# A change to a kernel

A Trainium2 kernel in Tile for eight cores. Each change is traced through the code before it is run; then its result is given, and at the end why.

## The inputs

From the reference program:

~~~python
D_MODEL = 2048
BATCH = 1
SEQ = 256
DEPTH = 2
CTX_LEN = 256
GRID_W = 64
D_MIX = D_MODEL
MLA_HEADS = 8
MLA_NOPE = 128
MLA_ROPE = 64
MLA_V = 128
MLA_W = MLA_HEADS * MLA_V
Q_LORA = 512
KV_LORA = 256
ROPE_THETA = 10000.0
Q_BLOCK = 128
SCALE = (MLA_NOPE + MLA_ROPE) ** -0.5
HY_W = D_MIX - MLA_W
CONV_W = 3
FILT_EMB = 33
FILT_HIDDEN = 64
FILT_TARGET = 1e-2
FILT_FAST_DECAY = 0.3
FILT_SLOW_DECAY = 1.5
EPS = 1e-6
OFF_Q = 0
OFF_KV = OFF_Q + Q_LORA
OFF_KR = OFF_KV + KV_LORA
OFF_GM = OFF_KR + MLA_ROPE
OFF_HY = OFF_GM + MLA_W
OFF_GH = OFF_HY + 3 * HY_W
N_IN = OFF_GH + HY_W
kernel_name = "hymba_mla_hyena_prefix_dit"
F32 = jnp.float32
_drawn_inputs = setup_float32
def setup_float32(seed: int = 0) -> dict:
    key = jax.random.key(0)
    ks = iter(jax.random.split(key, 32))
    def nrm(shape, s):
        return jax.random.normal(next(ks), shape, F32) * s
    def gain(shape):
        return 1.0 + nrm(shape, 0.05)
    return {
        "x": nrm((BATCH, SEQ, D_MODEL), 1.0),
        "c": nrm((BATCH, D_MODEL), 1.0),
        "ctx": nrm((BATCH, CTX_LEN, D_MODEL), 1.0),
        "c_ctx": nrm((D_MODEL,), 1.0),
        "ada_w": nrm((DEPTH, D_MODEL, 3 * D_MODEL), 0.5 * D_MODEL ** -0.5),
        "ada_b": nrm((DEPTH, 3 * D_MODEL), 0.01),
        "pre_g": gain((DEPTH, D_MODEL)),
        "w_in": nrm((DEPTH, D_MODEL, N_IN), D_MODEL ** -0.5),
        "q_norm_g": gain((DEPTH, Q_LORA)),
        "w_uq": nrm((DEPTH, Q_LORA, MLA_HEADS * (MLA_NOPE + MLA_ROPE)), Q_LORA ** -0.5),
        "kv_norm_g": gain((DEPTH, KV_LORA)),
        "w_ukv": nrm((DEPTH, KV_LORA, MLA_HEADS * (MLA_NOPE + MLA_V)), KV_LORA ** -0.5),
        "conv_w": nrm((DEPTH, CONV_W, 3 * HY_W), CONV_W ** -0.5),
        "conv_b": nrm((DEPTH, 3 * HY_W), 0.02),
        "filt_w1": nrm((DEPTH, FILT_EMB, FILT_HIDDEN), FILT_EMB ** -0.5),
        "filt_b1": nrm((DEPTH, FILT_HIDDEN), 0.1),
        "filt_freq": gain((DEPTH, FILT_HIDDEN)),
        "filt_w2": nrm((DEPTH, FILT_HIDDEN, FILT_HIDDEN), FILT_HIDDEN ** -0.5),
        "filt_b2": nrm((DEPTH, FILT_HIDDEN), 0.1),
        "filt_w3": nrm((DEPTH, FILT_HIDDEN, 2 * HY_W), FILT_HIDDEN ** -0.5),
        "hy_D": nrm((DEPTH, HY_W), 1.0),
        "grp_g_mla": gain((DEPTH, MLA_W)),
        "grp_g_hy": gain((DEPTH, HY_W)),
        "w_out": nrm((DEPTH, D_MIX, D_MODEL), D_MIX ** -0.5),
        "post_g": gain((DEPTH, D_MODEL)),
    }
def setup_float32(seed=0):
    import zlib
    import numpy as np
    out = dict(_drawn_inputs(seed))
    spreads = {}
    factors = {'ada_b': 2.745,
     'q_norm_g': 8.0,
     'kv_norm_g': 3.339,
     'conv_b': 5.001,
     'filt_freq': 3.584,
     'grp_g_mla': 3.481,
     'grp_g_hy': 4.139}
    for name, (base, spread) in spreads.items():
        noise = np.random.default_rng([zlib.crc32(name.encode()), seed]).standard_normal(out[name].shape)
        drawn = base * np.exp(spread * noise) if base else spread * noise
        out[name] = __import__('jax').numpy.asarray(drawn.astype(out[name].dtype))
    for name, factor in factors.items():
        out[name] = (out[name] * factor).astype(out[name].dtype)
    return out
def setup_inputs():
    return {k: jnp.asarray(v).astype(jnp.bfloat16) for k, v in setup_float32(0).items()}
~~~

## The kernel

This version passes the check below. Parts that the changes do not touch are left out, as marked.

~~~python
import math
import numpy as np
import ml_dtypes
from concourse import mybir
import concourse.bass as bass
BF = mybir.dt.bfloat16
F32 = mybir.dt.float32
ACTF = mybir.ActivationFunctionType
ALU = mybir.AluOpType
AX = mybir.AxisListType
ALL8 = ("core_a", "core_b", "hbm")
GROUPS = [list(range(8))]
# ... lines 13 to 21 left out
def _constants():
# ... lines 23 to 29 left out
    for r in range(8):
        for l in range(2):
            row = 28 + l * 4 + r if r < 4 else (36 + l * 2 + r - 4 if r < 6 else 43)
# ... lines 33 to 37 left out
    C, S = np.cos(ang), np.sin(ang)
# ... lines 39 to 43 left out
    row = np.repeat(np.arange(rows), 64)
# ... lines 45 to 54 left out
    L = 256
# ... lines 56 to 59 left out
    zT = z.T
# ... lines 61 to 67 left out
def kernel(tc, ins, outs):
# ... lines 69 to 73 left out
    z_d = nc.inline_tensor(z_np, name="const_z")
# ... lines 75 to 77 left out
    with ExitStack() as es:
        pool = es.enter_context(tc.sbuf_pool(name="one", bufs=1))
        wk = es.enter_context(tc.sbuf_pool(name="work", bufs=2))
        psp = es.enter_context(tc.psum_pool(name="ps", bufs=8))
        def ps(shape, dt=F32, name="ps"):
            return psp.tile(shape, dt, name=name, tag="ps")
        def T(shape, dt, name):
            return pool.tile(shape, dt, name=name)
        from contextlib import contextmanager
        class Exchange:
            def __init__(self, cc, dsts):
                self.cc, self.dsts, self.inc = cc, dsts, {}
            def send(self, i, src, **kw):
                self.inc[i] = self.cc.remote_dma_broadcast_einops(self.dsts[i], src, remote_sem=self.cc.sems[i], **kw)
            def wait(self, i):
                self.cc.wait_inc(self.cc.sems[i], self.inc[i], acquire=[self.dsts[i]])
        @contextmanager
        def exchange(dsts):
            with tc.collective(replica_groups=GROUPS, shared_outs=dsts, sems=len(dsts)) as cc:
                yield Exchange(cc, dsts)
        def coll(dst, src, **kw):
            with exchange([dst]) as ex:
                ex.send(0, src, **kw)
                ex.wait(0)
# ... lines 102 to 104 left out
        def bulk(out_ap, in_ap):
            d = sp.dma_start(out=out_ap, in_=in_ap)
            if len(chain) >= 4:
                tc.add_manual_dep(d.ins, chain[-4].ins.name, DEP, reason="throttle")
            if held:
                tc.add_manual_dep(d.ins, held.pop().ins.name, DEP, reason="behind an exchange")
            chain.append(d)
        def hold(ins):
            held[:] = [ins]
# ... lines 114 to 118 left out
        def load_ada(l, m, k):
            t = adat[l, m, k] = wk.tile([128, 8, 256], BF, name=f"ada{l}{m}{k}", tag="ada", bufs=8)
            v = ins["ada_w"][l].rearrange("(h k p) (m g) -> h m p k g", p=128, h=2, m=3)
            bulk(t[:], v[k, m][:, :, feat])
# ... lines 123 to 125 left out
        idn = idt[:]
        prm = T([64, 128], BF, "prm")
        nc.gpsimd.memset(prm[:], 1.0)
        zT = T([33, 256], F32, "zT")
        fw1 = T([33, 2, 64], BF, "fw1")
        fw2 = T([128, 64], BF, "fw2")
        crow = T([10, 256], BF, "crow")
        frow = T([3, 128], BF, "frow")
        xr = T([128, 4, 256], BF, "xr")
        for s, nm in enumerate(("x", "ctx")):
            nc.scalar.dma_start(out=xr[:, 2 * s:2 * s + 2, :], in_=ins[nm][0].rearrange("(t p) f -> p t f", p=128))
            cv = ins["c"][0] if s == 0 else ins["c_ctx"][:]
            nc.scalar.dma_start(out=cst[16 * s:16 * s + 16, :], in_=cv.rearrange("(k p) -> k p", p=128))
        load_ada(0, 1, 0)
        load_ada(0, 1, 1)
        sp.dma_start(out=crow[0:6, :], in_=ins["ada_b"].rearrange("l (m g) -> (l m) g", m=3)[:, feat])
        sp.dma_start(out=crow[6:8, :], in_=ins["pre_g"][:, feat])
        sp.dma_start(out=crow[8:10, :], in_=ins["post_g"][:, feat])
        xs = T([128, 4], F32, "xs")
        junk2 = T([128, 256], BF, "junk2")
        for t in range(2):
            nc.vector.scalar_tensor_tensor(junk2[:], xr[:, t, :], 1.0, xr[:, t, :], ALU.mult, ALU.mult, accum_out=xs[:, t:t + 1])
        junk3 = T([128, 256], BF, "junk3")
        for t in range(2, 4):
            last = nc.scalar.activation(junk3[:], xr[:, t, :], ACTF.Square, accum_out=xs[:, t:t + 1])
        hold(last)
        load_ada(0, 0, 0)
        load_ada(0, 0, 1)
        GCOL = {"lora": 0, "x0": 1856, "x1": 2880, "v": 3904, "gh": 4928, "gm": 832}
        win = {}
        def load_win(l, g, c):
            if c == 0:
                win[l, g] = pool.tile([128, 2, 8, 128], BF, name=f"win{l}{g}", tag=f"win{g}")
            v = ins["w_in"][l].rearrange("(h i c p) n -> c h p i n", p=128, h=2, c=2)
            bulk_cols = bass.ds(pid * 128 + GCOL[g], 128)
            for h in range(2):
                bulk(win[l, g][:, c, h * 4:(h + 1) * 4, :], v[c, h][:, :, bulk_cols])
        load_win(0, "lora", 0)
        load_win(0, "lora", 1)
# ... lines 165 to 169 left out
        def load_small(l):
            a = T([128, 4, 192], BF, f"wuq{l}")
            bulk(a[:], ins["w_uq"][l].rearrange("(k p) n -> p k n", p=128))
            b = T([128, 2, 256], BF, f"wukv{l}")
            bulk(b[:], ins["w_ukv"][l].rearrange("(k p) n -> p k n", p=128))
            wuq[l], wukv[l] = a, b
# ... lines 176 to 182 stand in the diff
        onest = T([128, 128], BF, "onest")
        nc.vector.memset(onest[:], 1.0)
        ones = onest[:]
        cd = T([128, 2688], BF, "cd")
        Fw = cd[:, 0:1024].rearrange("p (a b) -> p a b", a=2)
# ... lines 188 to 192 left out
        def rsq(dst, src, scale):
            m = wk.tile(list(dst.shape), F32, name="rsm", tag=f"rsm{dst.shape[1]}", bufs=3)
            nc.vector.tensor_scalar(m[:], src, scale, EPS, ALU.mult, ALU.add)
# ... lines 196 to 198 left out
        def rsq_act(dst, src, scale):
            m = wk.tile(list(dst.shape), F32, name="rsa", tag=f"rsa{dst.shape[1]}", bufs=3)
            nc.scalar.activation(m[:], src, ACTF.Sqrt, bias=epst[:], scale=scale)
            nc.vector.reciprocal(dst, m[:])
        def load_sqrt():
            m = wk.tile([128, 1], F32, name="rsl", tag="rsl")
            nc.scalar.activation(m[:], epst[:], ACTF.Sqrt)
        def act_copy(dst, src, **kw):
            nc.scalar.activation(dst, src, ACTF.Copy, **kw)
        FP = 520
        A, SH, G, hxg = {}, {}, {}, {}
        sT = T([128, 16, 2], BF, "sT")
        cpar = T([128, 2, 10], F32, "cpar")
        EVERY = dict(repeat="R p f -> S p R f")
        def warm(n):
            pt = ps([128, 512], name="pwarm")
            for _ in range(n):
                nc.tensor.matmul(pt[:], idn, xr[:, 0:2, :].rearrange("p a b -> p (a b)"), start=True, stop=True)
        def silu_c():
            cT = ps([128, 32], BF, "cT")
            nc.tensor.transpose(cT[:], cst[:], idn[0:32, 0:32])
            cth = T([128, 32], F32, "cth")
            nc.scalar.activation(cth[:], cT[:], ACTF.Tanh, scale=0.5)
            csil = T([128, 32], F32, "csil")
            nc.vector.scalar_tensor_tensor(csil[:], cth[:], 1.0, cT[:], ALU.add, ALU.mult)
            nc.vector.tensor_scalar(sT[:].rearrange("p k v -> p v k"), csil[:].rearrange("p (v k) -> p v k", v=2), 0.5, None, ALU.mult)
# ... lines 225 to 238 left out
        def ada_scale(l):
            t = A[l] = T([128, 2, 2], F32, f"A{l}")
            for b, pt in enumerate(ada_acc(l, 1)):
                nc.vector.tensor_scalar(t[:, b], pt[:], cpar[:, b, l * 3 + 1:l * 3 + 2], cpar[:, b, 6 + l:7 + l], ALU.add, ALU.mult)
# ... lines 243 to 250 left out
        def token_rows(r, nm):
            nt = r.shape[1]
            rb = wk.tile([128, nt], BF, name="rb" + nm, tag="rb", bufs=4)
            nc.vector.tensor_copy(rb[:], r)
            pt = ps([128, nt * 128], name="row" + nm)
            for t in range(nt):
                nc.tensor.matmul(pt[:, t * 128:(t + 1) * 128], rb[:, t:t + 1].to_broadcast([128, 128]), idn, start=True, stop=True)
            return pt
        def modulate(l, b, src):
            hl = wk.tile([128, 512], BF, name="hxl", tag="hxl")
            nc.vector.tensor_scalar(hl[:, 0:256], src[:, 0:256], A[l][:, b, 0:1], SH[l][:, b, 0:1], ALU.mult, ALU.add)
            modulate.last = nc.scalar.activation(hl[:, 256:512], src[:, 256:512], ACTF.Identity, bias=SH[l][:, b, 1:2], scale=A[l][:, b, 1:2])
            return hl[:]
# ... lines 264 to 303 left out
        def filt3():
            for l in range(2):
                for t in range(2):
# ... lines 307 to 311 left out
                    nc.vector.tensor_tensor(hs[:, t, l, :], hh[:, 0], hh[:, 1], ALU.add)
                    if t == 0:
                        nc.vector.tensor_tensor(hs[0:1, 0, l, :], hs[0:1, 0, l, :], hyd[:, l, :], ALU.add)
                    nc.vector.tensor_tensor(hd[:, t, l, :], hh[:, 0], hh[:, 1], ALU.subtract)
        def filt4():
            for f in range(4):
                pt = ps([128, 256])
                src = hs if f < 2 else hd
                for t in range(2):
                    nc.tensor.matmul(pt[:], Fw[:, t, f * 128:(f + 1) * 128], src[:, t].rearrange("p l c -> p (l c)"), start=(t == 0), stop=(t == 1))
                act_copy(kf[:, f].rearrange("p l c -> p (l c)"), pt[:], scale=1.0 / 256)
        prmT = T([128, 64], F32, "prmT")
        gg = T([128, 64], F32, "gg")
        lgain = T([128, 2], F32, "lgain")
        def params():
            pt = ps([128, 64], BF)
            nc.tensor.transpose(pt[:], prm[:], idn[0:64, 0:64])
            nc.vector.tensor_copy(prmT[:], pt[:])
            plg = ps([128, 2])
            nc.tensor.matmul(plg[:], prm[:], oh[:], start=True, stop=True)
            nc.vector.tensor_copy(lgain[:], plg[:])
            nc.vector.tensor_scalar(gg[:], prmT[:], 0.5, None, ALU.mult)
        class Layer:
# ... lines 335 to 339 left out
            def proj(self, g, c):
                n = 512 if g == "lora" else self.n
                if c == 0:
                    self.acc[g] = ps([128, n], name="p" + g)
                pt, w = self.acc[g], win[self.l, g]
                for kk in range(8):
                    nc.tensor.matmul(pt[:], w[:, c, kk, :], hxg[self.l, c][:, kk, 0:n],
                                     start=(c == 0 and kk == 0), stop=(c == 1 and kk == 7))
            def tok_sums(self, sq, nt):
                pt = ps([128, nt])
# ... lines 350 to 362 stand in the diff
            def conv(self, g):
                l, pt, m = self.l, self.acc[g], {"x0": 0, "x1": 1, "v": 2}[g]
                col = lambda j: prmT[:, l * 9 + j * 3 + m: l * 9 + j * 3 + m + 1]
                b = prmT[:, 18 + l * 3 + m: 19 + l * 3 + m]
                o = wk.tile([128, self.nseg, 256], BF, name=f"cv{g}", tag=f"cv{g}", bufs=1)
                pv = pt[:].rearrange("p (s t) -> p s t", t=256)
                nc.scalar.activation(o[:].rearrange("p s t -> p (s t)"), pt[:], ACTF.Identity, bias=b, scale=col(1))
                nc.vector.scalar_tensor_tensor(o[:, :, 1:256], pv[:, :, 0:255], col(0), o[:, :, 1:256], ALU.mult, ALU.add)
                nc.vector.scalar_tensor_tensor(o[:, :, 0:255], pv[:, :, 1:256], col(2), o[:, :, 0:255], ALU.mult, ALU.add)
                setattr(self, "c" + g, o)
            def mul_u(self):
                self.u = wk.tile([128, self.n], BF, name="u", tag="u", bufs=1)
                flat = lambda t: t[:].rearrange("p s t -> p (s t)")
                nc.vector.tensor_tensor(self.u[:], flat(self.cx1), flat(self.cv), ALU.mult)
            def u_transpose(self):
                put = ps([128, 2, self.nseg, 128], BF)
                for s in range(self.nseg):
                    for t in range(2):
                        nc.tensor.transpose(put[:, t, s, :], self.u[:, s * 256 + t * 128: s * 256 + (t + 1) * 128], idn)
                self.uT = wk.tile([128, 2, self.nseg, 128], BF, name="uT", tag="uT", bufs=1)
                nc.vector.tensor_copy(self.uT[:], put[:])
            def u_freq(self):
                self.U = wk.tile([128, 4, self.nseg, 128], BF, name="U", tag="U", bufs=1)
                for half in range(2):
                    pU = ps([128, 2, self.nseg, 128])
# ... lines 388 to 392 left out
                    act_copy(self.U[:, half * 2: half * 2 + 2], pU[:])
            def freq_mul(self):
# ... lines 395 to 405 left out
                nc.vector.tensor_tensor(Y[:, 2:4], Y[:, 2:4], tm2[:], ALU.add)
                self.Y = Y
            def y_time(self):
                self.py = ps([128, self.n], name="py")
                for s in range(self.nseg):
                    for f in range(4):
                        nc.tensor.matmul(self.py[:, s * 256:(s + 1) * 256], self.Y[:, f, s, :], Iv[:, f, :], start=(f == 0), stop=(f == 3))
            def gate(self, g):
                pt = self.acc[g]
                th = wk.tile([128, self.n], BF, name="th", tag="th")
                nc.scalar.activation(th[:], pt[:], ACTF.Tanh, scale=0.5)
                sg = wk.tile([128, self.n], BF, name="s" + g, tag="s" + g, bufs=1)
                nc.vector.scalar_tensor_tensor(sg[:], th[:], 1.0, pt[:], ALU.add, ALU.mult)
                setattr(self, "s" + g, sg)
# ... lines 420 to 425 stand in the diff
                self.sent = nc.vector.tensor_copy(y[:, n:n + 2 * nt].bitcast(F32), pt[:])
                return y[:, 0:n + 2 * nt].bitcast(F32)
            def branch_tiles(self, nm):
                y = wk.tile([128, FP], BF, name="y" + nm, tag="y" + nm, bufs=1)
                sq = wk.tile([128, self.n], BF, name="q" + nm, tag="sq")
                return y, sq
            def branch_dst(self, nm):
                t = pool.tile([128, 8, FP], BF, name="yg" + nm, tag={"h": "ygh", "m": "lg"}[nm])
                setattr(self, "g" + nm, t)
                return t[:, :, 0:self.n + self.n // 64].bitcast(F32)
            def branch_rstd(self, nm):
                n, nt = self.n, self.n // 128
                st = getattr(self, "g" + nm)[:, :, n:n + 2 * nt].bitcast(F32).rearrange("p r t -> p t r")
                m = wk.tile([128, nt], F32, name=f"sm{nm}", tag=f"sm{nm}", bufs=1)
                nc.vector.tensor_reduce(m[:], st, AX.X, ALU.add)
# ... lines 441 to 453 stand in the diff
                cs = slice(s * 256, (s + 1) * 256)
# ... lines 455 to 465 stand in the diff
                pz = ps([128, 256], name="pz" + nm)
                for r in range(8):
                    nc.tensor.matmul(pz[:], g[:, r, t * 128:(t + 1) * 128], w[:, r, :], start=(r == 0), stop=(r == 7))
                return pz
            def q_proj(self):
                l, n, lg = self.l, self.n, self.lg
                pqn = ps([128, n], name="pqn")
                for k in range(4):
                    nc.tensor.matmul(pqn[:], wuq[l][:, k, 0:128], lg[:, k, 0:n], start=(k == 0), stop=(k == 3))
                pqr = ps([64, n], name="pqr")
# ... lines 476 to 479 left out
                act_copy(self.qr[:], pqr[:])
                act_copy(self.qn[:], pqn[:])
            def stat_rstd(self, src, nt, width, nm):
                m = wk.tile([128, nt], F32, name=f"sm{nm}", tag=f"sm{nm}", bufs=1)
                nc.vector.tensor_reduce(m[:], src, AX.X, ALU.add)
                r = wk.tile([128, nt], F32, name=f"sr{nm}", tag=f"sr{nm}", bufs=1)
                rsq(r[:], m[:], 1.0 / width)
                return r
            def lora_stats(self):
                st = self.lg[:, :, 512:520].bitcast(F32).rearrange("p r t -> p t r")
                self.rkv = self.stat_rstd(st[:, :, 4:6], 4, 256, "kv")
                self.rq = self.stat_rstd(st[:, :, 0:4], 4, 512, "q")
            def kv_rows(self):
                prk = token_rows(self.rkv[:], "k")
                nc.vector.tensor_scalar(self.rq[:], self.rq[:], SCALE, None, ALU.mult)
                self.rkr = wk.tile([128, 512], BF, name="rkr", tag="row", bufs=2)
                act_copy(self.rkr[:], prk[:])
            def rope(self, dst, src):
                pr = ps([64, 256])
# ... lines 499 to 502 left out
                nc.vector.tensor_tensor(dst, dst, rs[:], ALU.add)
            def rope_k(self):
                lg = self.lg
                self.kr = wk.tile([64, 512], BF, name="kr", tag="kr", bufs=1)
                act_copy(self.kr[:, 256:512], lg[0:64, 6, 256:512])
                self.rope(self.kr[:, 0:256], lg[0:64, 6, 0:256])
            def rope_q(self):
                self.rope(self.qr[:, 0:256], self.qr[:, 0:256])
            def kv_proj(self):
# ... lines 512 to 519 left out
            def kv_scale(self):
                self.kn = wk.tile([128, 512], BF, name="kn", tag="kn", bufs=1)
                nc.vector.tensor_tensor(self.kn[:], self.pkn[:], self.rkr[:], ALU.mult)
                self.vv = wk.tile([128, 4, 128], BF, name="vv", tag="vv", bufs=1)
                for t in range(4):
                    act_copy(self.vv[:, t, :], self.pvv[:, t, :], scale=self.rkv[:, t:t + 1])
            def scores(self, s):
                k0, nk = (0, 512) if s == 0 else (256, 256)
                res = []
                for qt in range(2):
                    qs = slice(s * 256 + qt * 128, s * 256 + (qt + 1) * 128)
                    rc = self.rq[:, s * 2 + qt:s * 2 + qt + 1]
                    pss = ps([128, nk])
# ... lines 533 to 539 left out
                    nc.scalar.activation(pe[:, 0:nk], pss[:], ACTF.Exp, bias=mx[:], scale=rc, accum_out=sm[:])
                    res.append((pe, sm))
                return res
            def softmax_div(self, res):
                dgs = []
                for pe, sm in res:
                    nc.vector.reciprocal(sm[:], sm[:])
                    dg = wk.tile([128, 128], BF, name="dg", tag="dg", bufs=4)
                    nc.vector.tensor_scalar(dg[:], idn, sm[:], None, ALU.mult)
                    dgs.append(dg)
                return dgs
            def attend(self, s, res, dgs, meanwhile=None):
# ... lines 552 to 554 left out
                self.po = ps([128, 256], name="po")
                pT = wk.tile([128, 4, 256], BF, name="pT", tag="pT", bufs=1)
                for kp in range(nk // 256):
                    ptt = ps([128, 2, 256])
# ... lines 559 to 564 left out
                    else:
                        act_copy(pT[:, 2:4, :], ptt[:])
                for kt in range(nk // 128):
                    nc.tensor.matmul(self.po[:], self.vv[:, k0 // 128 + kt, :], pT[:, kt, :], start=(kt == 0), stop=(kt == nk // 128 - 1))
        def accum_sq(dst, src):
            junk = wk.tile([128, 512], BF, name="junk", tag="junk", bufs=1)
            nc.scalar.activation(junk[:, 0:src.shape[1]], src, ACTF.Square, accum_out=dst)
        E = mybir.EngineType
# ... lines 573 to 589 stand in the diff
            nc.vector.tensor_reduce(S0[:], xsg[:].rearrange("p r t -> p t r"), AX.X, ALU.add)
            rsq_act(rx0[:], S0[:], 1.0 / 2048)
            ada_scale(0)
            xn = wk.tile([128, 4, 256], BF, name="xn", tag="U", bufs=1)
            for t in range(4):
                if t < 2:
                    nc.vector.tensor_scalar(xn[:, t, :], xr[:, t, :], rx0[:, t:t + 1], None, ALU.mult)
                else:
                    act_copy(xn[:, t, :], xr[:, t, :], scale=rx0[:, t:t + 1])
            phx = [ps([128, 512], BF, name="phx") for b in range(2)]
            for b in range(2):
                for t in range(4):
                    nc.tensor.transpose(phx[b][:, t * 128:(t + 1) * 128], xn[:, t, b * 128:(b + 1) * 128], idn)
            ada_shift(0)
            for b in range(2):
                hl = wk.tile([128, 512], BF, name="hxl", tag="hxl")
                for v in range(2):
                    vs = slice(v * 256, v * 256 + 256)
                    if b == 0:
                        nc.vector.tensor_scalar(hl[:, vs], phx[b][:, vs], A[0][:, b, v:v + 1], SH[0][:, b, v:v + 1], ALU.mult, ALU.add)
                    else:
                        last = nc.scalar.activation(hl[:, vs], phx[b][:, vs], ACTF.Identity, bias=SH[0][:, b, v:v + 1], scale=A[0][:, b, v:v + 1])
                ex.send(1 + b, hl[:], **EVERY)
            hold(last)
            load_win(0, "x1", 0)
            cw_v = ins["conv_w"].rearrange("l j (m c) -> (l j m) c", m=3)
            cb_v = ins["conv_b"].rearrange("l (m c) -> (l m) c", m=3)
            sp.dma_start(out=prm[0:18, :], in_=cw_v[:, mine])
            sp.dma_start(out=prm[18:24, :], in_=cb_v[:, mine])
            sp.dma_start(out=prm[24:26, :], in_=ins["grp_g_mla"][:, mine])
            sp.dma_start(out=prm[26:28, :], in_=ins["grp_g_hy"][:, mine])
            sp.dma_start(out=prm[28:36, :], in_=ins["q_norm_g"].rearrange("l (k p) -> (l k) p", p=128))
            sp.dma_start(out=prm[36:40, :], in_=ins["kv_norm_g"].rearrange("l (k p) -> (l k) p", p=128))
            sp.dma_start(out=oh[:], in_=oh_d[bass.ds(pid * 64, 64), :])
            w3v = ins["filt_w3"].rearrange("l k (b c) -> (l k) b c", b=2)
            sp.dma_start(out=fw3[:], in_=w3v[:, :, mine])
# ... lines 626 to 645 stand in the diff
                    nc.tensor.transpose(pt[:, t * 128:(t + 1) * 128], xr[:, t, b * 128:(b + 1) * 128], idn)
                act_copy(xT[:, b, :], pt[:])
            filt_prep()
            filt1()
            warm(6)
            L0, L1 = Layer(0), Layer(1)
            L = L0
            ex.wait(1)
# ... lines 654 to 748 stand in the diff
        pst = ps([128, 4, 3])
        for t in range(4):
            ts, sg = slice(t * 128, (t + 1) * 128), t // 2
            for b in range(2):
                nc.tensor.matmul(pst[:, t, 2:3], xzs[b][:, ts], gb[:, b, sg:sg + 1], start=(b == 0), stop=(b == 1))
            for b in range(2):
                nc.tensor.matmul(pst[:, t, 0:2], zqs[b][:, ts], gst[:, b, sg, :], start=(b == 0), stop=(b == 1))
# ... lines 756 to 877 stand in the diff
        fg = [pool.tile([128, 8, 256], BF, name="fg", tag=f"fg{t}") for t in range(2)]
        rp1 = T([128, 2], F32, "rp1")
        s1 = T([128, 2], F32, "s1")
        with exchange([szg[:], fg[0][:], fg[1][:]]) as ex:
            ex.send(0, sz[:], **EVERY)
            for t in range(2):
                nc.vector.tensor_tensor(g[:, t, :], z[:, t, :], G1[:], ALU.mult)
            ex.wait(0)
            nc.vector.tensor_reduce(s1[:], szg[:].rearrange("p r t -> p t r"), AX.X, ALU.add)
            rsq_act(rp1[:], s1[:], 1.0 / 2048)
            for t in range(2):
                nc.vector.scalar_tensor_tensor(fin[:, t, :], g[:, t, :], rp1[:, t:t + 1], x1r[:, t, :], ALU.mult, ALU.add)
                ex.send(1 + t, fin[:, t, :], **EVERY)
            for t in range(2):
                ex.wait(1 + t)
# ... lines 893 to 896 left out
~~~

## The check

Each version is built for the chip and then run in the instruction-level simulator with its race detector on. The run must end, and the outputs must be finite and agree with the reference within bounds. A version can fail by a data race, a semaphore race, a deadlock, NaN or inf, wrong values, a read of memory that it has not written, or a refusal by the build. The simulator fills memory that was never written with NaN and refuses most reads of bytes that still belong to an earlier tile. Tile gives a tile its slot at its first write; tiles of one tag take their slots in the order in which the code first writes them, while other ready work may be reordered; a deadlock over slots is found when the kernel is built. The race detector takes semaphore waits and drains, with what follows from them, as order. Queue order serves between TensorE's matmuls and transposes, except in the row-tile case below; on another engine it does not order a compute instruction's write after an earlier compute instruction's read, whatever the distance. It also counts as data races, when nothing orders them, two engines on one PSUM bank and 32-partition quadrant, reads included; two matmuls from different row tiles of one tiling mode into one bank and quadrant; and two Pool instructions in which different Q7 cores both read or both write the same 16 partitions, the cores being counted from each operand's start partition. A wait on an engine's compute instruction covers its earlier compute instructions. Most reads of SBUF or PSUM bytes last written under another tensor's name are refused, padding included.

## Change 1, to the kernel above

~~~diff
--- before.py
+++ after.py
@@ -176,7 +176,7 @@
         def load_wout(l):
             t = pool.tile([128, 2, 8, 256], BF, name=f"wout{l}", tag=f"wout{l}")
             v = ins["w_out"][l].rearrange("(g h i p) n -> g h p i n", g=2, h=2, p=128)
-            for g in (1, 0):
+            for g in range(2):
                 for h in range(2):
                     bulk(t[:, g, h * 4:(h + 1) * 4, :], v[g, h][:, :, feat])
             wout[l] = t
@@ -350,13 +350,16 @@
                 for t in range(nt):
                     nc.tensor.matmul(pt[:, t:t + 1], sq[:, t * 128:(t + 1) * 128], ones[:, 0:1], start=True, stop=True)
                 return pt
-            def lora_send(self):
+            def lora_prep(self):
                 l, pl = self.l, self.acc["lora"]
                 lst = wk.tile([128, FP], BF, name="lst", tag="lst", bufs=1)
                 lsq = wk.tile([128, 512], BF, name="lsq", tag="sq")
                 nc.scalar.activation(lsq[:], pl[:], ACTF.Square)
                 nc.vector.tensor_scalar(lst[:, 0:512], pl[:], lgain[:, l:l + 1], None, ALU.mult)
-                pt = self.tok_sums(lsq, 4)
+                self.lst, self.lsq = lst, lsq
+            def lora_send(self):
+                lst = self.lst
+                pt = self.tok_sums(self.lsq, 4)
                 nc.vector.tensor_copy(lst[:, 512:520].bitcast(F32), pt[:])
                 self.lg = pool.tile([128, 8, FP], BF, name="lg", tag="lg")
                 coll(self.lg[:].bitcast(F32), lst[:].bitcast(F32), repeat="R p f -> S p R f")
@@ -420,6 +423,8 @@
             def branch_seg(self, y, sq, src, sg, gcol, cs, own):
                 nc.scalar.activation(sq[:, cs], src[:, own], ACTF.Square)
                 nc.vector.scalar_tensor_tensor(y[:, cs], src[:, own], gg[:, gcol:gcol + 1], sg[:, cs], ALU.mult, ALU.mult)
+            def hy_sums(self):
+                self.branch_sums(*self.ht)
             def branch_sums(self, y, sq):
                 n, nt = self.n, self.n // 128
                 pt = self.tok_sums(sq, nt)
@@ -441,13 +446,15 @@
                 r = wk.tile([128, nt], F32, name=f"sr{nm}", tag=f"sr{nm}", bufs=1)
                 rsq_act(r[:], m[:], 1.0 / 1024)
                 return r
+            def hy_raw(self):
+                self.yh = wk.tile([128, self.n], BF, name="yr", tag="yr", bufs=1)
+                nc.vector.tensor_tensor(self.yh[:], self.py[:], self.cx0[:].rearrange("p s t -> p (s t)"), ALU.mult)
+                self.ht = self.branch_tiles("h")
+                nc.scalar.activation(self.ht[1][:], self.yh[:], ACTF.Square)
             def hy_rows(self):
-                yh = wk.tile([128, self.n], BF, name="yr", tag="yr", bufs=1)
-                nc.vector.tensor_tensor(yh[:], self.py[:], self.cx0[:].rearrange("p s t -> p (s t)"), ALU.mult)
-                y, sq = self.branch_tiles("h")
-                whole = slice(0, self.n)
-                self.branch_seg(y, sq, yh, self.sgh, 26 + self.l, whole, whole)
-                return self.branch_sums(y, sq)
+                y, n, l = self.ht[0], self.n, self.l
+                self.sent = nc.vector.scalar_tensor_tensor(y[:, 0:n], self.yh[:], gg[:, 26 + l:27 + l], self.sgh[:], ALU.mult, ALU.mult)
+                return y[:, 0:n + n // 64].bitcast(F32)
             def mla_seg(self, s):
                 if s == 0:
                     self.mt = self.branch_tiles("m")
@@ -455,11 +462,11 @@
                 self.branch_seg(*self.mt, self.po, self.sgm, 24 + self.l, cs, slice(0, 256))
             def mla_rows(self):
                 return self.branch_sums(*self.mt)
-            def out_cols(self, nm, b):
+            def out_cols(self, nm, b, cs=slice(0, 512)):
                 g, w = getattr(self, "g" + nm), wout[self.l][:, 1 if nm == "h" else 0]
-                pz = ps([128, self.n], name="pz" + nm)
+                pz = ps([128, cs.stop - cs.start], name="pz" + nm)
                 for r in range(8):
-                    nc.tensor.matmul(pz[:], w[:, r, b * 128:(b + 1) * 128], g[:, r, 0:self.n], start=(r == 0), stop=(r == 7))
+                    nc.tensor.matmul(pz[:], w[:, r, b * 128:(b + 1) * 128], g[:, r, cs], start=(r == 0), stop=(r == 7))
                 return pz
             def out_toks(self, nm, t):
                 g, w = getattr(self, "g" + nm), wout[self.l][:, 1 if nm == "h" else 0]
@@ -573,17 +580,17 @@
         order = tc.manual_schedule(engines={E.PE, E.DVE, E.Activation, E.Pool})
         es.enter_context(order)
         for i, nm in enumerate(("filt_b1", "filt_b2", "filt_freq")):
-            nc.gpsimd.dma_start(out=frow[i:i + 1, :], in_=ins[nm].rearrange("(o l) h -> o (l h)", o=1))
-        nc.gpsimd.dma_start(out=zT[:], in_=z_d[:])
-        nc.gpsimd.dma_start(out=fw1[:], in_=ins["filt_w1"].rearrange("l k h -> k l h"))
-        nc.gpsimd.dma_start(out=fw2[:], in_=ins["filt_w2"].rearrange("l k h -> (l k) h"))
-        silu_c()
+            silu_c()
         load_sqrt()
         xsg = T([128, 8, 4], F32, "xsg")
         S0 = T([128, 4], F32, "S0")
         rx0 = T([128, 4], F32, "rx0")
         xT = T([128, 2, 512], BF, "xT")
         with exchange([xsg[:], hx_dst(0, 0), hx_dst(0, 1)]) as ex:
+            nc.gpsimd.dma_start(out=frow[i:i + 1, :], in_=ins[nm].rearrange("(o l) h -> o (l h)", o=1))
+            nc.gpsimd.dma_start(out=zT[:], in_=z_d[:])
+            nc.gpsimd.dma_start(out=fw1[:], in_=ins["filt_w1"].rearrange("l k h -> k l h"))
+            nc.gpsimd.dma_start(out=fw2[:], in_=ins["filt_w2"].rearrange("l k h -> (l k) h"))
             ex.send(0, xs[:], **EVERY)
             col_params()
             ex.wait(0)
@@ -626,20 +633,23 @@
             sp.dma_start(out=dec[:].rearrange("p a b c -> p (a b c)"), in_=dd_d[mine, :])
             sp.dma_start(out=hyd[:], in_=ins["hy_D"].rearrange("(o l) c -> o l c", o=1)[:, :, mine])
             load_win(0, "x1", 1)
-            for g in ("v", "x0"):
+            for g in ("v", "gm"):
                 for c in range(2):
                     load_win(0, g, c)
             for i in range(3):
                 w = (1024, 1024, 640)[i]
                 bulk(cd[:, i * 1024:i * 1024 + w], cd_d[:, i * 1024:i * 1024 + w])
             load_small(0)
-            for c in range(2):
-                load_win(0, "gh", c)
-            for c in range(2):
-                load_win(0, "gm", c)
+            for g in ("x0", "gh"):
+                for c in range(2):
+                    load_win(0, g, c)
+            load_wout(0)
             for k in range(2):
                 load_ada(0, 2, k)
-            load_wout(0)
+            for k in range(2):
+                load_ada(1, 1, k)
+            for k in range(2):
+                load_ada(1, 0, k)
             for b in range(2):
                 pt = ps([128, 512], BF)
                 for t in range(4):
@@ -654,95 +664,116 @@
             L.proj("lora", 0)
             filt_prep2()
             filt2()
-            params()
             ex.wait(2)
             L.proj("lora", 1)
-        L.lora_send()
-        L.proj("x1", 0)
-        filt3()
-        L.proj("x1", 1)
-        L.conv("x1")
-        L.proj("v", 0)
-        L.proj("v", 1)
-        L.conv("v")
-        L.mul_u()
-        L.proj("x0", 0)
-        filt4()
-        L.lora_stats()
-        L.proj("x0", 1)
-        L.u_transpose()
-        L.u_freq()
-        L.q_proj()
-        L.kv_proj()
-        L.kv_rows()
-        L.freq_mul()
-        L.proj("gh", 0)
-        L.conv("x0")
-        L.kv_scale()
-        L.rope_q()
-        L.rope_k()
-        L.proj("gh", 1)
-        L.gate("gh")
-        L.y_time()
-        r0 = L.scores(0)
-        with exchange([L.branch_dst("h")]) as ex:
+            params()
+        def body(L):
+            first = L.l == 0
+            L.lora_prep()
+            L.proj("x1", 0)
+            L.lora_send()
+            L.proj("x1", 1)
+            L.conv("x1")
+            if first:
+                filt3()
+            L.proj("v", 0)
+            L.proj("v", 1)
+            L.conv("v")
+            L.mul_u()
             L.proj("gm", 0)
-            ex.send(0, L.hy_rows(), **EVERY)
-            hold(L.sent)
-            for k in range(2):
-                load_ada(1, 1, k)
-            load_win(1, "lora", 0)
-            r1 = L.scores(1)
-            d0 = L.softmax_div(r0)
             L.proj("gm", 1)
-            d1 = L.softmax_div(r1)
-            L.attend(0, r0, d0)
             L.gate("gm")
-            L.attend(1, r1, d1, L.mla_seg)
-            L.mla_seg(1)
-            ex.wait(0)
-        with exchange([L.branch_dst("m")]) as ex:
+            L.lora_stats()
+            L.q_proj()
+            L.kv_proj()
+            L.kv_rows()
+            L.rope_q()
+            L.rope_k()
+            L.kv_scale()
+            L.u_transpose()
+            L.u_freq()
+            if first:
+                filt4()
+            r = [L.scores(0)]
+            L.proj("x0", 0)
+            L.freq_mul()
+            if first:
+                r.append(L.scores(1))
+            L.proj("x0", 1)
+            L.conv("x0")
+            d = [L.softmax_div(q) for q in r]
+            return r, d
+        def branches(L, ex, r, d, mid):
+            L.attend(0, r[0], d[0])
+            L.y_time()
+            L.mla_seg(0)
+            if L.l == 0:
+                L.attend(1, r[1], d[1])
+                L.mla_seg(1)
+            L.proj("gh", 0)
             ex.send(0, L.mla_rows(), **EVERY)
             hold(L.sent)
-            for k in range(2):
-                load_ada(1, 0, k)
-            load_win(1, "lora", 1)
+            mid()
+            L.hy_raw()
+            L.proj("gh", 1)
+            L.hy_sums()
+            L.gate("gh")
+            ex.send(1, L.hy_rows(), **EVERY)
+            hold(L.sent)
+        L = L0
+        r, d = body(L)
+        def more():
+            for c in range(2):
+                load_win(1, "lora", c)
+        with exchange([L.branch_dst("m"), L.branch_dst("h")]) as ex:
+            branches(L, ex, r, d, more)
             load_win(1, "x1", 0)
+            load_win(1, "x1", 1)
+            load_win(1, "v", 0)
+            load_sqrt()
+            ex.wait(0)
+            rm = L.branch_rstd("m")
+            pz = [L.out_cols("m", 0)]
+            prm_ = token_rows(rm[:], "m")
+            rmr = wk.tile([128, 512], BF, name="rmr", tag="row", bufs=2)
+            act_copy(rmr[:], prm_[:])
+            pz.append(L.out_cols("m", 1))
             ada_gate(0)
+            ada_scale(1)
+            zm = []
+            for b in range(2):
+                t = wk.tile([128, 512], BF, name="zm", tag="zh", bufs=2)
+                nc.vector.tensor_tensor(t[:], pz[b][:], rmr[:], ALU.mult)
+                zm.append(t)
             gst = T([128, 2, 2, 2], BF, "gst")
             nc.vector.memset(gst[:], 1.0)
             nc.vector.tensor_tensor(gst[:, :, :, 1], G[0][:], G[0][:], ALU.mult)
             gb = T([128, 2, 2], BF, "gb")
             nc.vector.tensor_copy(gb[:], G[0][:])
-            load_sqrt()
-            rh = L.branch_rstd("h")
-            zh = []
-            pz = [L.out_cols("h", 0)]
-            prh = token_rows(rh[:], "h")
-            rhr = wk.tile([128, 512], BF, name="rhr", tag="row", bufs=2)
-            act_copy(rhr[:], prh[:])
-            pz.append(L.out_cols("h", 1))
-            for b in range(2):
-                t = wk.tile([128, 512], BF, name="zh", tag="zh", bufs=2)
-                nc.vector.tensor_tensor(t[:], pz[b][:], rhr[:], ALU.mult)
-                zh.append(t)
-            ada_scale(1)
-            ex.wait(0)
-        rm = L.branch_rstd("m")
-        zs, zqs, xzs, zgs = [], [], [], []
+            ag = T([128, 2, 2], F32, "ag")
+            nc.vector.tensor_tensor(ag[:], A[1][:], G[0][:], ALU.mult)
+            ax = T([128, 2, 512], BF, "ax")
+            for b in range(2):
+                for v in range(2):
+                    vs = slice(v * 256, v * 256 + 256)
+                    act_copy(ax[:, b, vs], xT[:, b, vs], scale=A[1][:, b, v:v + 1])
+            ex.wait(1)
+        rh = L.branch_rstd("h")
+        zs, zqs, xzs = [], [], []
         for b in range(2):
-            pz = L.out_cols("m", b)
-            if b == 0:
-                prm_ = token_rows(rm[:], "m")
-                rmr = wk.tile([128, 512], BF, name="rmr", tag="row", bufs=2)
-                act_copy(rmr[:], prm_[:])
             z = wk.tile([128, 512], BF, name="z", tag="z", bufs=2)
-            nc.vector.tensor_tensor(z[:], pz[:], rmr[:], ALU.mult)
-            nc.vector.tensor_tensor(z[:], z[:], zh[b][:], ALU.add)
             zq = wk.tile([128, 512], BF, name="zq", tag="zq", bufs=2)
-            nc.scalar.activation(zq[:], z[:], ACTF.Square)
             xz = wk.tile([128, 512], BF, name="xz", tag="xz", bufs=2)
-            nc.vector.tensor_tensor(xz[:], z[:], xT[:, b, :], ALU.mult)
+            for cs in ((slice(0, 512),), (slice(0, 256), slice(256, 512)))[b]:
+                pz = L.out_cols("h", b, cs)
+                if b == 0:
+                    prh = token_rows(rh[:], "h")
+                    rhr = wk.tile([128, 512], BF, name="rhr", tag="row", bufs=2)
+                    act_copy(rhr[:], prh[:])
+                nc.vector.tensor_tensor(z[:, cs], pz[:], rhr[:, cs], ALU.mult)
+                nc.vector.tensor_tensor(z[:, cs], z[:, cs], zm[b][:, cs], ALU.add)
+                nc.scalar.activation(zq[:, cs], z[:, cs], ACTF.Square)
+                nc.vector.tensor_tensor(xz[:, cs], z[:, cs], xT[:, b, cs], ALU.mult)
             zs.append(z)
             zqs.append(zq)
             xzs.append(xz)
@@ -756,122 +787,96 @@
         st_ = T([128, 12], F32, "st")
         sent = nc.vector.tensor_copy(st_[:], pst[:].rearrange("p t q -> p (t q)"))
         stg = T([128, 8, 12], F32, "stg")
-        x1T = T([128, 2, 512], BF, "x1T")
+        x1r = T([128, 2, 256], BF, "x1r")
         with exchange([stg[:], hx_dst(1, 0), hx_dst(1, 1)]) as ex:
             ex.send(0, st_[:], **EVERY)
             hold(sent)
-            load_win(1, "x1", 1)
-            load_win(1, "v", 0)
-            for b in range(2):
-                g = wk.tile([128, 512], BF, name="zg", tag="zg", bufs=2)
-                nc.vector.tensor_scalar(g[:, 0:256], zs[b][:, 0:256], G[0][:, b, 0:1], None, ALU.mult)
-                act_copy(g[:, 256:512], zs[b][:, 256:512], scale=G[0][:, b, 1:2])
-                zgs.append(g)
+            load_win(1, "v", 1)
+            load_win(1, "gm", 0)
+            az = T([128, 2, 512], BF, "az")
+            for b in range(2):
+                nc.vector.tensor_scalar(az[:, b, 0:256], zs[b][:, 0:256], ag[:, b, 0:1], None, ALU.mult)
+                act_copy(az[:, b, 256:512], zs[b][:, 256:512], scale=ag[:, b, 1:2])
             ada_shift(1)
             ex.wait(0)
             sr = T([128, 4, 3], F32, "sr")
             nc.vector.tensor_reduce(sr[:].rearrange("p t q -> p (t q)"), stg[:].rearrange("p r q -> p q r"), AX.X, ALU.add)
             rp = T([128, 4], F32, "rp")
             rsq_act(rp[:], sr[:, :, 0], 1.0 / 2048)
-            prp = token_rows(rp[:], "p")
             t2 = T([128, 4], F32, "t2")
             nc.vector.tensor_tensor(t2[:], sr[:, :, 1], rp[:], ALU.mult)
             nc.vector.scalar_tensor_tensor(t2[:], sr[:, :, 2], 2.0, t2[:], ALU.mult, ALU.add)
             nc.vector.tensor_tensor(t2[:], t2[:], rp[:], ALU.mult)
             nc.vector.tensor_tensor(t2[:], t2[:], S0[:], ALU.add)
-            rx1 = T([128, 4], F32, "rx1")
-            rsq_act(rx1[:], t2[:], 1.0 / 2048)
-            prx = token_rows(rx1[:], "x")
-            rpr = wk.tile([128, 512], BF, name="rpr", tag="row", bufs=2)
-            act_copy(rpr[:], prp[:])
+            rx1 = T([128, 2, 4], F32, "rx1")
+            rsq_act(rx1[:, 0], t2[:], 1.0 / 2048)
+            nc.vector.tensor_tensor(rx1[:, 1], rx1[:, 0], rp[:], ALU.mult)
+            prx = token_rows(rx1[:, 0], "x")
+            prz = token_rows(rx1[:, 1], "z")
+            rxr = wk.tile([128, 512], BF, name="rxr", tag="row", bufs=2)
+            act_copy(rxr[:], prx[:])
+            rzr = wk.tile([128, 512], BF, name="rzr", tag="row", bufs=2)
+            act_copy(rzr[:], prz[:])
             for b in range(2):
                 u = wk.tile([128, 512], BF, name="zr", tag="zh", bufs=2)
-                nc.vector.tensor_tensor(u[:], zgs[b][:], rpr[:], ALU.mult)
-                nc.vector.tensor_tensor(x1T[:, b, :], u[:], xT[:, b, :], ALU.add)
-                v = wk.tile([128, 512], BF, name="xv", tag="z", bufs=2)
-                sent = nc.vector.tensor_tensor(v[:], x1T[:, b, :], prx[:], ALU.mult)
-                ex.send(1 + b, modulate(1, b, v), **EVERY)
-            hold(sent)
-            load_win(1, "v", 1)
-            for c in range(2):
-                load_win(1, "gh", c)
+                nc.vector.tensor_tensor(u[:], ax[:, b], rxr[:], ALU.mult)
+                v = wk.tile([128, 512], BF, name="xv", tag="zq", bufs=2)
+                nc.vector.tensor_tensor(v[:], az[:, b], (prz if b == 0 else rzr)[:], ALU.mult)
+                nc.vector.tensor_tensor(v[:], v[:], u[:], ALU.add)
+                hl = wk.tile([128, 512], BF, name="hxl", tag="hxl")
+                last = nc.vector.tensor_scalar(hl[:, 0:256], v[:, 0:256], SH[1][:, b, 0:1], None, ALU.add)
+                nc.scalar.activation(hl[:, 256:512], v[:, 256:512], ACTF.Identity, bias=SH[1][:, b, 1:2])
+                ex.send(1 + b, hl[:], **EVERY)
+            hold(last)
+            load_win(1, "gm", 1)
             load_small(1)
-            for g in ("x0", "gm"):
+            for g in ("x0", "gh"):
                 for c in range(2):
                     load_win(1, g, c)
-            load_wout(1)
             for k in range(2):
                 load_ada(1, 2, k)
-            for b in range(2):
-                ex.wait(1 + b)
-        L = L1
-        L.proj("lora", 0)
-        L.proj("x1", 0)
-        L.proj("v", 0)
-        L.proj("lora", 1)
-        L.lora_send()
-        L.proj("x1", 1)
-        L.conv("x1")
-        L.proj("v", 1)
-        L.conv("v")
-        L.mul_u()
-        L.proj("gh", 0)
-        L.proj("gh", 1)
-        L.lora_stats()
-        L.q_proj()
-        L.kv_proj()
-        L.u_transpose()
-        L.u_freq()
-        L.kv_rows()
-        L.rope_q()
-        L.rope_k()
-        L.gate("gh")
-        L.kv_scale()
-        L.proj("x0", 0)
-        L.freq_mul()
-        r0 = L.scores(0)
-        L.proj("x0", 1)
-        L.y_time()
-        L.conv("x0")
-        L.proj("gm", 0)
-        with exchange([L.branch_dst("h")]) as ex:
-            d0 = L.softmax_div(r0)
-            L.proj("gm", 1)
-            L.gate("gm")
-            ex.send(0, L.hy_rows(), **EVERY)
-            L.attend(0, r0, d0)
-            L.mla_seg(0)
-            ex.wait(0)
-        x1r = T([128, 2, 256], BF, "x1r")
+            load_wout(1)
+            L = L1
+            prz2 = ps([128, 2, 256], BF)
+            for b in range(2):
+                g = wk.tile([128, 256], BF, name="zg", tag="zg", bufs=2)
+                nc.vector.tensor_scalar(g[:], zs[b][:, 0:256], G[0][:, b, 0:1], None, ALU.mult)
+                for t in range(2):
+                    nc.tensor.transpose(prz2[:, t, b * 128:(b + 1) * 128], g[:, t * 128:(t + 1) * 128], idn)
+            for t in range(2):
+                nc.vector.scalar_tensor_tensor(x1r[:, t, :], prz2[:, t, :], rp[:, t:t + 1], xr[:, t, :], ALU.mult, ALU.add)
+            warm(8)
+            ex.wait(1)
+            L.proj("lora", 0)
+            ex.wait(2)
+            L.proj("lora", 1)
+        r, d = body(L)
         G1 = T([128, 256], BF, "G1")
-        with exchange([L.branch_dst("m")]) as ex:
-            ex.send(0, L.mla_rows(), **EVERY)
-            load_sqrt()
-            rh = L.branch_rstd("h")
-            zh1 = wk.tile([128, 2, 256], BF, name="zh", tag="zh", bufs=2)
-            for t in range(2):
-                pz = L.out_toks("h", t)
-                act_copy(zh1[:, t, :], pz[:], scale=rh[:, t:t + 1])
+        def gate_row():
             ada_gate(1)
-            pt = ps([128, 2, 256], BF)
-            for t in range(2):
-                for b in range(2):
-                    nc.tensor.transpose(pt[:, t, b * 128:(b + 1) * 128], x1T[:, b, t * 128:(t + 1) * 128], idn)
-            act_copy(x1r[:], pt[:])
             prg = ps([128, 2, 128])
             for b in range(2):
                 dg = wk.tile([128, 128], BF, name="dgg", tag="dg", bufs=4)
                 nc.vector.tensor_scalar(dg[:], idn, G[1][:, b, 0:1], None, ALU.mult)
                 nc.tensor.matmul(prg[:, b, :], ones, dg[:], start=True, stop=True)
             act_copy(G1[:], prg[:].rearrange("p b f -> p (b f)"))
+        with exchange([L.branch_dst("m"), L.branch_dst("h")]) as ex:
+            branches(L, ex, r, d, gate_row)
+            load_sqrt()
             ex.wait(0)
-        rm = L.branch_rstd("m")
+            rm = L.branch_rstd("m")
+            zm1 = wk.tile([128, 2, 256], BF, name="zm", tag="zh", bufs=2)
+            for t in range(2):
+                pz = L.out_toks("m", t)
+                act_copy(zm1[:, t, :], pz[:], scale=rm[:, t:t + 1])
+            ex.wait(1)
+        rh = L.branch_rstd("h")
         sz = T([128, 2], F32, "sz")
         z = wk.tile([128, 2, 256], BF, name="z", tag="z", bufs=2)
-        g = wk.tile([128, 2, 256], BF, name="zg", tag="zg", bufs=2)
+        g = wk.tile([128, 2, 256], BF, name="zg2", tag="zg2", bufs=2)
         for t in range(2):
-            pz = L.out_toks("m", t)
-            nc.vector.scalar_tensor_tensor(z[:, t, :], pz[:], rm[:, t:t + 1], zh1[:, t, :], ALU.mult, ALU.add)
+            pz = L.out_toks("h", t)
+            nc.vector.scalar_tensor_tensor(z[:, t, :], pz[:], rh[:, t:t + 1], zm1[:, t, :], ALU.mult, ALU.add)
             accum_sq(sz[:, t:t + 1], z[:, t, :])
         szg = T([128, 8, 2], F32, "szg")
         fin = T([128, 2, 256], BF, "fin")
~~~

### Trace

1. The hunks, in order.
- load_wout: `for g in range(2)` changes only the order of the pieces.
- lora_prep/lora_send: split in two. Tags "lst" and "sq" stay, and `lgain` is read in the prep.
- hy_sums, hy_raw, hy_rows: the old hy_rows is split. Tags "yr", "yh", "sq".
- out_cols: takes a column slice `cs`.
- Prologue: the loop over `("filt_b1", "filt_b2", "filt_freq")` now holds `silu_c()`. The four gpsimd DMA lines (`frow`, `zT`, `fw1`, `fw2`) move into the exchange body.
- Loads: win, wout and ada are reordered. Ada (1,1) and (1,0) load early.
- Main: `body` and `branches` are shared by both layers. The m and h exchanges become one with two semaphores. New tiles include ag, ax, az, rx1 [128,2,4], prz2, zg2 and zm1, and x1T is gone.

2. The lora split. `self.lst, self.lsq` are set in lora_prep. The only PE work between prep and send is `L.proj("x1", 0)`. lsq is in tag "sq" with bufs 2, and no other "sq" tile appears before tok_sums. Columns 0:512 of lst come from the tensor_scalar and 512:520 from the tensor_copy, so the full 520 sent are written. `params()` now follows `L.proj("lora", 1)` but still precedes `body(L)`, so lgain is written before its read. This closes.

3. The hyena split. With n=512, nt=4, branch_sums writes y[:, 512:520] (bitcast F32, 4 values), and hy_rows writes y[:, 0:512] and returns 0:520. With n=256, nt=2, the statistics are 256:260 and the return is 0:260. branch_dst gives 0:n+n//64, which is 520 and 260. sq is fully written by the Square before `L.hy_sums()`. `self.sgh` is written by `L.gate("gh")` before hy_rows. `yh = py * cx0` has one PSUM operand, which is legal for VectorE. Sizes and operands agree.

4. PSUM slots, tag "ps", 8 banks. In body, lora and x1 are live with tok_sums (3). After conv x1 and the lst copy, v and then gm come and go. kv_proj holds pkn and pvv with prk and pr (4) until kv_scale. Scores add two pss, freed by the Exp, next to x0. In branches, po, ptt and py are live, then gh, the token sums and, for layer 1, gate_row's tiles. No point in the printed order needs nine at once, so no slot cycle appears.

5. Work tags. "row" (2): rkr is last read in kv_scale, then rmr and rhr, then rxr and rzr, which may wait for readers that come earlier in program order. "zh" (2): zm for b=0,1 are read in the z loop before the two `zr`. "zq" (2): xv reuses it after the pst matmuls have read zqs. "z" (2): zs are read for az and again for zg; the next "z" tile comes after the last exchange of layer 1. "dg" (4): layer 0 makes four, layer 1 two plus gate_row's two. "ada" (8): the ninth and tenth tiles, ada (1,0), reuse those of (0,1), which ada_scale(0) reads before the loads are written. "lg": the m destination replaces self.lg, whose visible readers all sit in body. None of these locks up.

6. The layer-1 algebra. The old x1 was x + z·G·rp, normalised by rx1 and scaled by A. The new form is ax·rx1 + az·(rx1·rp), with ax = xT·A[1] and az = z·G·A[1] (`ag`). `rx1[:, 1]` is rx1·rp. `token_rows(rx1[:, 0], "x")` sees shape [128,4]. `v = az * (prz if b == 0 else rzr)` again has at most one PSUM operand. A[1] comes from `ada_scale(1)`, which stands before ag. x1r is rebuilt from transposed zg times rp plus xr, for image tokens 0..255. The result is the same value up to rounding.

7. The prologue. Does the loop still load what it loaded? The new code reads:
`for i, nm in enumerate(("filt_b1", "filt_b2", "filt_freq")):` followed by `silu_c()`. Trips i=0, 1 and 2 each call silu_c and issue no DMA. Can three calls hurt? cth and csil come from the bufs=1 pool under a repeated name; each later call takes the slot after the earlier call's reader, and sT is rewritten with equal values. That part is only waste.

8. Next, `nc.gpsimd.dma_start(out=frow[i:i + 1, :], in_=ins[nm]...)` now stands inside `with exchange(...)`, outside any loop. After the loop i = 2 and nm = "filt_freq". It runs once, writing frow[2:3, :]. frow was made by `frow = T([3, 128], BF, "frow")`. Before the change, i=0 wrote row 0 (filt_b1), i=1 row 1 (filt_b2) and i=2 row 2. Now rows 0 and 1 have no printed writer, neither DMA nor memset; prm gets a memset at its creation, but frow gets none beside it.

9. Is frow read? The filter preparation (`filt_prep()`, `filt1()`, `filt_prep2()`, `filt2()`) has its bodies left out. Rows 0 and 1 are the only on-chip copy of filt_b1 and filt_b2 that the printed code ever loaded, and the filter MLP needs both biases. Those calls remain after the exchange's first wait. So the two bias rows are read with nothing written to them. frow is a bufs=1 tile under its own name, so the bytes are unwritten and hold NaN. The fault would also reach filt3, hs and kf and through them both layers, yet the read comes before that.

10. Do the other three moved DMAs matter? zT, fw1 and fw2 are each written once, whole, before filt_prep in program order. Their position inside the exchange only delays them. No fault there.

11. Weighing. The one certain fault is frow[0:2, :], lost because the loop variable is used after the loop; it holds on every schedule, in the first filter stage. No slot cycle, illegal operand or unordered access was found ahead of it. The forecast is a refused or NaN-fed read of never-written memory, named by its cause as an unwritten read; NaN downstream is the second reading.

Verdict before the run: it reads memory that it has not written, or goes out of bounds (chance of passing: 3 in 100).

### Result

The version produced NaN or inf.

~~~text
concourse.bass_interp.WorkerFailure: Worker process crashed during simulation: 1 (exit code 1), 2 (exit code 1), 3 (exit code 1), 4 (exit code 1), 5 (exit code 1), 6 (exit code 1), 7 (exit code 1), 8 (exit code 1)
Worker 1 raised bass_rust.NonfiniteError: ps_388 has 256 nan elements, 66.66666666666666%
(The other workers' errors are in this exception's `raised`, and on stderr.)
~~~

## Trying a fix

Steps 8 and 9 found it: only `frow[2:3, :]` is written. The message's 256 NaN elements, at 66.67%, imply 384 in `ps_388`, likely `frow` transposed to [128, 3] by a left-out line; rows 0 and 1 give 2 × 128 = 256.

~~~diff
--- before.py
+++ after.py
@@ -580,6 +580,5 @@
         order = tc.manual_schedule(engines={E.PE, E.DVE, E.Activation, E.Pool})
         es.enter_context(order)
-        for i, nm in enumerate(("filt_b1", "filt_b2", "filt_freq")):
-            silu_c()
+        silu_c()
         load_sqrt()
         xsg = T([128, 8, 4], F32, "xsg")
@@ -588,5 +587,6 @@
         xT = T([128, 2, 512], BF, "xT")
         with exchange([xsg[:], hx_dst(0, 0), hx_dst(0, 1)]) as ex:
-            nc.gpsimd.dma_start(out=frow[i:i + 1, :], in_=ins[nm].rearrange("(o l) h -> o (l h)", o=1))
+            for i, nm in enumerate(("filt_b1", "filt_b2", "filt_freq")):
+                nc.gpsimd.dma_start(out=frow[i:i + 1, :], in_=ins[nm].rearrange("(o l) h -> o (l h)", o=1))
             nc.gpsimd.dma_start(out=zT[:], in_=z_d[:])
             nc.gpsimd.dma_start(out=fw1[:], in_=ins["filt_w1"].rearrange("l k h -> k l h"))
~~~

The loop again drives the three row loads, so all of `frow` is written before the filter stages read it, and `silu_c()` runs once, as before the change. The loads stay inside the exchange. No tile or slot is added. The remaining risk is a fault in the merged exchanges or the new layer 1 algebra that the early NaN hid; the printed slots and operands show none. Chance of passing: 90 in 100.

The patched version passed the check.

The pass confirms the missing row loads as the fault, in the simulator only (the patched version was not run on a chip). The patch cures it: all three rows of `frow` have a writer again. It adds no order and gives up nothing of the change, since the loads stay inside the exchange. Taking `silu_c()` out of the loop removes two repeated calls and was not tested alone. That `ps_388` is `frow` transposed rests on a left-out line.

## Why change 1 failed

The rule that decides the case comes from the stated check and the loop in the code: the simulator fills memory that was never written with NaN, and a Python statement after a loop runs once, with the loop variables at their last values. Before the change the load was the loop's body, so each of the three rows had its own writer.

On a chip the harm would be real too (not run): both filter biases are never loaded, so the filter would use whatever bytes lie in those rows.

The trace in hindsight. The cause was right, but the verdict named an unwritten read, and the run reported NaN, which step 11 had only as its second reading. Steps 7 to 9 decided it.

Step 5 is false in "comes after the last exchange of layer 1": the layer-1 "z" tile follows the m and h exchange, but `with exchange([szg[:], fg[0][:], fg[1][:]]) as ex:` still comes after it.

Step 9 rested on left-out filter bodies, and step 4 on left-out parts of kv_proj, rope and attend. The build settled the slot and tag doubts, and the pass of the patched version settles the algebra doubts in the simulator.

To carry over. When a statement is moved out of a Python loop that unrolls a kernel, check every use of the loop variables in it, and count which rows of the destination still have a writer.
